# A change to a kernel

A Trainium2 kernel in Tile for eight cores. Each change is traced through the code before it is run; then its result is given, and at the end why.

## The inputs

From the reference program:

~~~python
D_MODEL = 1024
BATCH = 1
SEQ = 512
DEPTH = 2
N_ATT_HEADS = 8
HEAD_DIM = 64
ATT_W = N_ATT_HEADS * HEAD_DIM
N_IDX_HEADS = 4
IDX_DIM = HEAD_DIM
INDEX_TOPK_MAX = 256
Q_BLOCK = 128
D_SSM = D_MODEL
SSM_HEAD_DIM = 64
N_SSM_HEADS = D_SSM // SSM_HEAD_DIM
N_GROUPS = 2
D_STATE = 128
CONV_K = 4
CHUNK = 128
CONV_CH = D_SSM + 2 * N_GROUPS * D_STATE
ROPE_THETA = 10000.0
EPS = 1e-6
NEG = -1e30
IN_SIZES = (ATT_W, HEAD_DIM, HEAD_DIM, ATT_W,
            N_IDX_HEADS * IDX_DIM, IDX_DIM, N_IDX_HEADS,
            D_SSM, CONV_CH, N_SSM_HEADS,
            D_MODEL, D_MODEL)
N_IN = sum(IN_SIZES)
kernel_name = 'hybrid_dsa_ssd_gated_merge_adaln'
_drawn_inputs = setup_float32
def setup_float32(seed: int = 0) -> dict:
    key = jax.random.key(0)
    ks = jax.random.split(key, 16)
    f32 = jnp.float32
    x = jax.random.normal(ks[0], (BATCH, SEQ, D_MODEL), f32)
    c = jax.random.normal(ks[1], (BATCH, D_MODEL), f32)
    w_ada = jax.random.normal(ks[2], (DEPTH, D_MODEL, 3 * D_MODEL), f32) * (0.5 * D_MODEL ** -0.5)
    b_ada = jax.random.normal(ks[3], (DEPTH, 3 * D_MODEL), f32) * 0.02
    norm_g = 1.0 + 0.05 * jax.random.normal(ks[4], (DEPTH, D_MODEL), f32)
    w_in = jax.random.normal(ks[5], (DEPTH, D_MODEL, N_IN), f32) * D_MODEL ** -0.5
    conv_w = jax.random.normal(ks[6], (DEPTH, CONV_K, CONV_CH), f32) * CONV_K ** -0.5
    conv_b = jax.random.normal(ks[7], (DEPTH, CONV_CH), f32) * 0.02
    dt0 = jnp.exp(jax.random.uniform(ks[8], (DEPTH, N_SSM_HEADS), f32, math.log(1e-3), math.log(1e-1)))
    dt_bias = dt0 + jnp.log(-jnp.expm1(-dt0))
    a_log = jnp.log(jax.random.uniform(ks[9], (DEPTH, N_SSM_HEADS), f32, 1.0, 16.0))
    d_skip = 1.0 + 0.1 * jax.random.normal(ks[10], (DEPTH, N_SSM_HEADS), f32)
    ssm_norm_g = 1.0 + 0.05 * jax.random.normal(ks[11], (DEPTH, D_SSM), f32)
    w_branch_a = jax.random.normal(ks[12], (DEPTH, ATT_W, D_MODEL), f32) * ATT_W ** -0.5
    w_branch_s = jax.random.normal(ks[13], (DEPTH, D_SSM, D_MODEL), f32) * D_SSM ** -0.5
    w_out = jax.random.normal(ks[14], (DEPTH, D_MODEL, D_MODEL), f32) * D_MODEL ** -0.5
    final_g = 1.0 + 0.05 * jax.random.normal(ks[15], (D_MODEL,), f32)
    return {'x': x, 'c': c, 'w_ada': w_ada, 'b_ada': b_ada, 'norm_g': norm_g, 'w_in': w_in,
            'conv_w': conv_w, 'conv_b': conv_b, 'dt_bias': dt_bias, 'a_log': a_log, 'd_skip': d_skip,
            'ssm_norm_g': ssm_norm_g, 'w_branch_a': w_branch_a, 'w_branch_s': w_branch_s,
            'w_out': w_out, 'final_g': final_g}
def setup_float32(seed=0):
    import zlib
    import numpy as np
    out = dict(_drawn_inputs(seed))
    spreads = {}
    factors = {'b_ada': 2.943, 'norm_g': 3.164, 'conv_b': 8.0, 'd_skip': 3.542, 'ssm_norm_g': 4.864}
    for name, (base, spread) in spreads.items():
        noise = np.random.default_rng([zlib.crc32(name.encode()), seed]).standard_normal(out[name].shape)
        drawn = base * np.exp(spread * noise) if base else spread * noise
        out[name] = __import__('jax').numpy.asarray(drawn.astype(out[name].dtype))
    for name, factor in factors.items():
        out[name] = (out[name] * factor).astype(out[name].dtype)
    return out
def setup_inputs():
    return {k: jnp.asarray(v).astype(jnp.bfloat16) for k, v in setup_float32(0).items()}
~~~

## The kernel

This version passes the check below. Parts that the changes do not touch are left out, as marked.

~~~python
import numpy as np
import ml_dtypes
from concourse import mybir, bass
A = mybir.AluOpType
F = mybir.ActivationFunctionType
AX = mybir.AxisListType
BF = mybir.dt.bfloat16
F32 = mybir.dt.float32
F32R = mybir.dt.float32r
G8 = [list(range(8))]
def input_shard_spec():
    s = ("core_a", "core_b", "hbm")
    return {"x": (None, s, None), "w_ada": (None, None, s)}
def _tables():
    L, hd = 512, 64
    inv = 10000.0 ** (-np.arange(0, hd, 2, dtype=np.float32) / hd)
    ang = np.arange(L, dtype=np.float32)[:, None] * inv.astype(np.float32)[None, :]
    ang = np.concatenate([ang, ang], -1)
    cos, sin = np.cos(ang), np.sin(ang)
    sgn = np.concatenate([-np.ones(32), np.ones(32)]).astype(np.float32)
    rope = np.stack([cos, sin * sgn[None]], 1).astype(np.float32)
    ropeT = np.stack([cos.T, (sin * sgn[None]).T], 1)
# ... lines 23 to 31 left out
def kernel(tc, ins, outs):
    nc = tc.nc
    V, S, T, P, SY = nc.vector, nc.scalar, nc.tensor, nc.gpsimd, nc.sync
# ... lines 35 to 46 left out
    with ExitStack() as es:
# ... lines 48 to 50 left out
        pc = es.enter_context(tc.psum_pool(name="pc", bufs=4))
        pss = es.enter_context(tc.psum_pool(name="ps", bufs=4))
        es.enter_context(tc.manual_schedule(engines={mybir.EngineType.SP, mybir.EngineType.PE, mybir.EngineType.DVE, mybir.EngineType.Activation, mybir.EngineType.Pool}))
        def cps(name):
            return pc.tile([128, 512], F32, name=name, tag="c")
        def sps(name):
            return pss.tile([128, 512], F32, name=name, tag="s")
        def exchange(stream, *items):
            with tc.collective(replica_groups=G8, shared_outs=[d for d, *_ in items], sems=len(items), stream=stream) as cc:
                for i, (d, s_, kind, pat) in enumerate(items):
                    cc.remote_dma_broadcast_einops(d, s_, remote_sem=cc.sems[i], **{kind: pat})
                for i, (d, *_) in enumerate(items):
                    cc.wait_inc(cc.sems[i], 16, acquire=[d])
        AG = ("repeat", "R p f -> S p R f")
        A2A = ("rearrange", "R p (S f) -> S p R f")
        def load(dst, src, step):
            for k in range(0, dst.shape[1], step):
                SY.dma_start(out=dst[:, k:k + step], in_=src[:, k:k + step])
        def kp(src):
            return src.rearrange("(k p) n -> p k n", p=128)
        stg = cp.tile([72, 128], BF, name="stg")
        stb = cp.tile([48, 128], BF, name="stb")
        brow = cp.tile([1, 2, 3, 128], BF, name="brow")
        cst = cp.tile([128, 5, 128], BF, name="cst")
        warm = cp.tile([1, 8], F32, name="warm")
# ... lines 76 to 78 left out
        S.dma_start(out=cst[:, 0], in_=cst_d[:, 0, :])
        wada = [wp.tile([128, 8, 384], BF, name=f"wada{l}", tag="wo1", bufs=1) for l in range(2)]
        load(wada[0], kp(ins["w_ada"][0]), 4)
        xr = ap.tile([64, 1024], BF, name="xr", tag="fc", bufs=5)
        S.dma_start(out=xr[:], in_=ins["x"][0])
        identf_t = cp.tile([128, 128], F32, name="identf")
        S.dma_start(out=stg[8:24, :], in_=ins["norm_g"].rearrange("l (k p) -> (l k) p", p=128))
        S.dma_start(out=stg[24:72, :], in_=ins["b_ada"].rearrange("l (k p) -> (l k) p", p=128))
        S.dma_start(out=identf_t[:], in_=idf_d[:, :])
        S.dma_start(out=cst[:, 1:5], in_=cst_d[:, 1:5, :])
        grp = pid // 4
        offs = [pid * 128, 1024 + grp * 128, 1280 + grp * 128]
        hp = cp.tile([128, 3, 2, 2], BF, name="hp")
        rope = cp.tile([64, 2, 64], F32, name="rope")
        causal = cp.tile([128, 256], F32, name="causal")
        ropeT = cp.tile([64, 2, 512], F32, name="ropeT")
        W = [{}, {}]
        def load_loc(l, halves=(0, 1)):
            w = W[l]
            wl = kp(w_in[l])
            if 0 in halves:
                w["loc"] = wp.tile([128, 8, 468], BF, name="wloc", tag="wloc", bufs=1)
            for kh in halves:
                ks = slice(kh * 4, kh * 4 + 4)
                for c0, c1, o in ((0, 324, 1152), (324, 452, 512), (452, 468, 4036)):
                    SY.dma_start(out=w["loc"][:, ks, c0:c1], in_=wl[:, ks, o:o + c1 - c0])
        def load_bc(l):
            W[l]["bc"] = wp.tile([128, 8, 512], BF, name="wbc", tag="wbc", bufs=1)
            load(W[l]["bc"], kp(w_in[l])[:, :, 3524:4036], 4)
        def load_col(l, a, b):
            if a == 0:
                W[l]["col"] = wp.tile([128, 8, 640], BF, name="wcol", tag="wcol", bufs=1)
            for c0, o, n in [(0, 2500 + pid * 128, 128), (128, 1476 + pid * 128, 128), (256, pid * 64, 64), (320, 640 + pid * 64, 64),
                             (384, 4052 + pid * 128, 128), (512, 5076 + pid * 128, 128)][a:b]:
                load(W[l]["col"][:, :, c0:c0 + n], kp(w_in[l])[:, :, bass.ds(o, n)], 8 if l == 0 else 4)
        gscr = cp.tile([1, 8], F32, name="gscr")
        gscb = cp.tile([1, 8], BF, name="gscb")
        def gate_on(apx):
            SY.dma_start(out=gscr[0:1, 0:1] if apx.dtype == F32 else gscb[0:1, 0:2], in_=apx)
        def load_out(l, nm):
# ... lines 119 to 121 left out
            if nm == "o":
                ts = [ap.tile([128, 4, 1024], BF, name="wo0", tag="hall1"), wp.tile([128, 4, 1024], BF, name="wo1", tag="wo1", bufs=1)]
            else:
                ts = [wp.tile([128, nk, 1024], BF, name="w" + nm, tag="w" + nm, bufs=1)]
# ... lines 126 to 134 left out
        identf = identf_t[:]
        identb = cst[:, 0, :]
        u1b, t2b, negdup = cst[:, 1, :], cst[:, 2, :], cst[:, 3, :]
        onesf_t = cp.tile([128, 128], F32, name="onesf")
        P.memset(onesf_t[:], 1.0)
        onesf = onesf_t[:]
        maskz = cp.tile([128, 2, 256], BF, name="maskz")
        P.memset(maskz[:], 0.0)
        wz = maskz[:].rearrange("p a b -> p (a b)")
        zrow = cp.tile([1, 128], BF, name="zrow")
        V.memset(zrow[:], 0.0)
        onesb = cp.tile([1, 512], BF, name="onesb")
        V.memset(onesb[:], 1.0)
        def trans(dst_ps, src, ident):
            T.transpose(dst_ps, src, ident)
        pT = pc.tile([128, 128], BF, name="pT", tag="c")
        trans(pT[:, 0:8], stg[0:8, :], identb[0:8, 0:8])
        cT = cp.tile([128, 8], F32, name="cT")
        V.tensor_copy(cT[:], pT[:, 0:8])
        th = cp.tile([128, 8], F32, name="th")
        S.activation(th[:], cT[:], F.Tanh, scale=0.5)
        sc = cp.tile([128, 8], F32, name="sc")
        sqr = ap.tile([64, 1024], BF, name="sqr", tag="fc", bufs=5)
        ssq0 = cp.tile([64, 1], F32, name="ssq0")
# ... lines 159 to 161 left out
        schl = cp.tile([128, 8, 2], BF, name="schl")
        V.tensor_copy(schl[:, :, 0], sc[:])
        V.tensor_tensor(schl[:, :, 1], sc[:], schl[:, :, 0], A.subtract)
        xT_ps = pc.tile([128, 8, 64], BF, name="xT_ps", tag="c")
        for k in range(8):
            trans(xT_ps[:, k], xr[:, k * 128:(k + 1) * 128], identb[0:64, 0:64])
        xT = ap.tile([128, 8, 64], F32, name="xT", tag="xT", bufs=2)
        V.tensor_copy(xT[:], xT_ps[:])
        prB = cp.tile([128, 48], F32, name="prB")
        hpf = cp.tile([128, 3, 2, 2], F32, name="hpf")
        Dc = cp.tile([128, 2], F32, name="Dc")
        browh = cp.tile([1, 2, 3, 128], BF, name="browh")
        mhalf = cp.tile([128, 1], F32, name="mhalf")
        V.memset(mhalf[:], -0.5)
        def rs_bcast(ms_of, n, width, name):
            ms = ap.tile([64, width], F32, name=name + "ms", tag="ms")
            V.tensor_scalar(ms[:], ms_of, 1.0 / n, 1e-6, A.mult, A.add)
            rs = ap.tile([64, width], F32, name=name + "rs", tag="rs")
            P.tensor_tensor(rs[:], ms[:], mhalf[0:64, :].to_broadcast([64, width]), A.pow)
            return rs
        def bcast_rows(rs, width, name, mk=cps):
            rb = mk(name + "rb")
            for j in range(width):
                T.matmul(rb[:, j * 64:(j + 1) * 64], lhsT=rs[:, j:j + 1].to_broadcast([64, 128]), rhs=identf[0:64, 0:64], start=True, stop=True)
            return rb
        def warmup(n):
            wps = cps("wps")
            for _ in range(n):
                T.matmul(wps[:], lhsT=wz[:, 0:128], rhs=wz[:], start=True, stop=True)
        moda = []
        def small_loads():
            for i in range(3):
                SY.dma_start(out=stb[24 + i * 8:32 + i * 8, :], in_=conv_w.rearrange("l t c -> (l t) c")[:, bass.ds(offs[i], 128)])
                SY.dma_start(out=brow[0:1, :, i, :], in_=conv_b[:, bass.ds(offs[i], 128)].unsqueeze(0))
            for i, n in enumerate(("dt_bias", "a_log", "d_skip")):
                SY.dma_start(out=hp[:, i], in_=ins[n][:, bass.ds(pid * 2, 2)].unsqueeze(0).to_broadcast([128, 2, 2]))
            SY.dma_start(out=stb[0:16, :], in_=ins["ssm_norm_g"].rearrange("l (k p) -> (l k) p", p=128))
            SY.dma_start(out=stb[16:24, :], in_=ins["final_g"].rearrange("(k p) -> k p", p=128))
        def modulation(l):
            mps = pss.tile([128, 6], F32, name="mps", tag="s")
            for m in range(3):
                for k in range(8):
                    T.matmul(mps[:, m * 2:m * 2 + 2], lhsT=wada[l][:, k, m * 128:(m + 1) * 128], rhs=schl[:, k, :], start=(k == 0), stop=(k == 7))
            modl = cp.tile([128, 3], F32, name=f"modl{l}")
            V.tensor_reduce(modl[:], mps[:].rearrange("p (a b) -> p a b", b=2), axis=AX.X, op=A.add)
            if l == 0:
                gate_on(modl[0:1, 0:1])
            ma = cp.tile([128, 8, 3], F32, name=f"moda{l}")
            exchange("m", (ma[:], modl[:], *AG))
            moda.append(ma)
# ... lines 212 to 214 left out
        prT_ps = pc.tile([128, 72], BF, name="prT_ps", tag="c")
        trans(prT_ps[:], stg[:], identb[0:72, 0:72])
        prT = cp.tile([128, 72], F32, name="prT")
# ... lines 218 to 220 left out
        xh = ap.tile([128, 8, 64], F32, name="xh", tag="fc", bufs=5)
# ... lines 222 to 225 left out
        for hf in range(2):
# ... lines 227 to 229 left out
        mod = cp.tile([128, 2, 24], F32, name="mod")
        A1 = cp.tile([128, 2, 8], F32, name="A1")
        gate = cp.tile([128, 2, 8], F32, name="gate")
        def mod_finish(l):
            V.tensor_tensor(mod[:, l].rearrange("p (r m) -> p r m", m=3), moda[l][:],
                            prT[:, 24 + 24 * l:48 + 24 * l].rearrange("p (r m) -> p r m", m=3), A.add)
            V.scalar_tensor_tensor(A1[:, l], mod[:, l, 8:16], 1.0, prT[:, 8 + 8 * l:16 + 8 * l], A.add, A.mult)
            V.tensor_scalar(gate[:, l], mod[:, l, 16:24], 0.5, None, A.mult)
        def late_params():
            ps_ = pc.tile([128, 48], BF, name="prB_ps", tag="c")
            trans(ps_[:], stb[:], identb[0:48, 0:48])
            V.tensor_copy(hpf[:], hp[:])
            S.activation(hpf[:, 1], hpf[:, 1], F.Exp)
            V.tensor_copy(Dc[0:64, :], hpf[0:64, 2, :, 0])
            V.tensor_copy(Dc[64:128, :], hpf[64:128, 2, :, 1])
            V.tensor_scalar(browh[:], brow[:], 0.5, None, A.mult)
            V.tensor_scalar(hpf[:, 1], hpf[:, 1], -1.0, None, A.mult)
            prps.append(ps_)
        prps = []
        def late_params2():
            V.tensor_copy(prB[:, 0:24], prps[0][:, 0:24])
            V.tensor_scalar(prB[:, 24:48], prps[0][:, 24:48], 0.5, None, A.mult)
        def bc(apx):
            return apx.unsqueeze(2).to_broadcast([128, apx.shape[1], 64])
        def rowsum(dst, sq, ks):
            for k in ks:
                T.matmul(dst, lhsT=sq[:, k], rhs=onesf[:, 0:1] if sq.dtype == F32 else t2b[:, 127:128], start=(k == ks[0]), stop=(k == ks[-1]))
        def split_hl(src, dst):
            V.tensor_copy(dst[:, 0], src)
            V.tensor_tensor(dst[:, 1], src, dst[:, 0], A.subtract)
        def projT(ps_of, wt, cs, ks, rhs, np_, first=0, last=None):
            last = last or (lambda c, k: k == ks[-1])
            for c in cs:
                for k in ks:
                    T.matmul(ps_of(c), lhsT=wt(k, c * 128), rhs=rhs[:, 0:np_, k, :], start=(k == first), stop=last(c, k))
        dgs = {}
        def build_dg(l, i):
            dg = ap.tile([128, 4, 128], F32R if l == 0 else BF, name="dg", tag="dg", bufs=3)
            col = 24 + i * 8 + l * 4
            for t in range(4):
                if l == 0 and i != 2:
                    S.activation(dg[:, t], identf, F.Copy, scale=prB[:, col + t:col + t + 1])
                else:
                    P.tensor_scalar(dg[:, t], identf, prB[:, col + t:col + t + 1], None, A.mult)
            dgs[i] = dg
        xsum = [None]
        xdz = []
        TK = [[9, 4, 8, 1, 3, 0, 0, 0, 0], [3, 5, 8, 1, 3, 1, 1, 1, 1]]
        rs0 = None
        for l in range(2):
            hp_prec = l == 0
            AD = F32 if hp_prec else BF
            SD = F32R if hp_prec else BF
            npass = 2 if hp_prec else 1
            PW = 64 * npass
            w = W[l]
            hl = ap.tile([128, 2, 8, 64], BF, name="hl", tag="hl")
            if l == 0:
                h = ap.tile([128, 8, 64], F32, name="h", tag="fc", bufs=5)
                hli = ap.tile([128, 8, 2, 64], BF, name="hli", tag="fs", bufs=4)
# ... lines 290 to 299 left out
            else:
# ... lines 301 to 304 left out
                Q2 = ap.tile([2, 468], F32, name="Q2")
                S.activation(Q2[:], Qp[0:2, 0:468], F.Copy)
                ko = (4, 5, 6, 7, 0, 1, 2, 3)
                for k in ko:
                    if k == 1:
                        rb = bcast_rows(rs1, 1, "n1")
                    T.matmul(loc[:, 0:468], lhsT=hli[:, k].rearrange("p i f -> p (i f)"), rhs=w["loc"][:, k], start=(k == ko[0]), stop=(k == ko[-1]))
                Qs = cps("Qs")
                T.matmul(Qs[0:64, 0:468], lhsT=onesf[0:2, 0:64], rhs=Q2[:], start=True, stop=True)
                rbs = ap.tile([128, 64], F32, name="rbs", tag="rd")
# ... lines 315 to 318 left out
            hall = [ap.tile([128, 8, 8, 64], BF, name=f"hall{i}", tag=f"hall{i}") for i in range(npass)]
# ... lines 320 to 323 left out
            xz = ap.tile([128, 4, 2, 128], SD, name="xdz", tag="xdz")
# ... lines 325 to 331 left out
            def bcproj(cs):
                projT(lambda c: bcp[:, c * PW:(c + 1) * PW], lambda k, c0: w["bc"][:, k, c0:c0 + 128], cs, range(8), hl, npass)
            ll = ap.tile([64, 468], F32, name="ll", tag="fs", bufs=4)
            for c0, c1 in ((0, 320), (320, 468)):
                S.activation(ll[:, c0:c1], loc[64:128, c0:c1], F.Copy)
            def llsum(cs):
                V.tensor_tensor(ll[:, cs], ll[:, cs], loc[0:64, cs], A.add)
                if l == 1:
                    V.scalar_tensor_tensor(ll[:, cs], ll[:, cs], rs1[:], Qs[0:64, cs], A.mult, A.add)
            llsum(slice(0, 320))
            if l == 1:
                bcproj(range(4))
            def rope_rows(dst, src, nh, tag):
                s3 = src.rearrange("p (h d) -> p h d", d=64)
                B = ap.tile([64, nh, 64], F32, name="ropeB", tag=tag)
                V.tensor_tensor(dst, s3, rope[:, 0:1, :].to_broadcast([64, nh, 64]), A.mult)
                V.tensor_tensor(B[:, :, 0:32], s3[:, :, 32:64], rope[:, 1:2, 0:32].to_broadcast([64, nh, 32]), A.mult)
                V.tensor_tensor(B[:, :, 32:64], s3[:, :, 0:32], rope[:, 1:2, 32:64].to_broadcast([64, nh, 32]), A.mult)
                V.tensor_tensor(dst, dst, B[:], A.add)
            qk = ap.tile([64, 6, 64], F32, name="qk", tag="qk")
            rope_rows(qk[:, 0:5], ll[:, 0:320], 5, "ropeB5")
            V.tensor_copy(qk[:, 5], qk[:, 4])
            llsum(slice(320, 468))
            warmup(6)
            tp = cps("tp")
            trans(tp[:, 0:64], qk[:, 4:6].rearrange("p a b -> p (a b)"), identf[0:64, 0:64])
            trans(tp[:, 64:128], qk[:, 0:2].rearrange("p a b -> p (a b)"), identf[0:64, 0:64])
            trans(tp[:, 128:192], qk[:, 2:4].rearrange("p a b -> p (a b)"), identf[0:64, 0:64])
            def cmm(pp, i, ps, ks=range(8)):
                for k in ks:
                    T.matmul(pp[:], lhsT=w["col"][:, k, i * 128:(i + 1) * 128], rhs=hall[ps][:, :, k, :], start=(k == 0 and ps == 0), stop=(k == 7 and ps == npass - 1))
            def cproj(i, pp):
                for ps in range(npass):
                    cmm(pp, i, ps)
                return pp
            xsp = sps("xsp")
            if l == 1:
                warmup(1)
            cmm(xsp, 0, 0)
            wi = ap.tile([128, 4], F32, name="wi", tag="wi")
            dtl = ap.tile([128, 16], F32, name="dtl", tag="dtl")
            kvs = ap.tile([128, 128], AD, name="kvs", tag="kvs")
# ... lines 374 to 377 left out
            for hf in range(2):
                hs = slice(hf * 64, hf * 64 + 64)
                S.activation(kvs[hs, 64:128], ll[:, 388:452], F.Copy)
            kr = ap.tile([64, 2, 64], F32, name="kr", tag="kr")
            kiT = ap.tile([128, 64], F32, name="kiT", tag="kiT")
            V.tensor_copy(kiT[:], tp[:, 0:64])
            rope_rows(kr[:, 0:1], ll[:, 324:388], 1, "ropeB1")
            V.tensor_copy(kr[:, 1], kr[:, 0])
            qiT = ap.tile([128, 2, 64], F32, name="qiT", tag="qiT")
            V.tensor_copy(qiT[:].rearrange("p a b -> p (a b)"), tp[:, 64:192])
            kia = ap.tile([128, 8, 64], F32, name="kia", tag="kia")
            dta = ap.tile([128, 8, 2], F32, name="dta", tag="dta")
# ... lines 390 to 397 left out
            kva = ap.tile([128, 8, 128], AD, name="kva", tag="kva")
# ... lines 399 to 401 left out
            bcl = ap.tile([128, 256], AD, name="bcl", tag="bcl")
            bca = ap.tile([128, 8, 256], AD, name="bca", tag="big")
# ... lines 404 to 410 left out
            else:
                exchange("ki", *kix, bcx)
                gate_on(kva[0:1, 0, 0:2])
                for nm in "sao":
                    load_out(1, nm)
            def convin(i, src):
                xp = ap.tile([128, 515], SD, name=f"xp{i}", tag="xp", bufs=2)
                V.memset(xp[:, 0:3].bitcast(F32) if hp_prec else xp[:, 0:3], 0.0)
                S.activation(xp[:, 3:515] if i == 0 else xp[:, 3:515].rearrange("p (r f) -> p r f", f=64), src, F.Copy)
                return xp
            def conv(i, xp, odt):
                dg = dgs[i]
                cv = sps(f"cv{i}")
                for t in range(4):
                    T.matmul(cv[:], lhsT=dg[:, t], rhs=xp[:, t:t + 512], start=(t == 0), stop=False)
                T.matmul(cv[:], lhsT=browh[0:1, l, i], rhs=onesb[0:1, :], start=False, stop=True)
                tt = ap.tile([128, 512], F32, name="tt", tag="fs", bufs=4)
                S.activation(tt[:], cv[:], F.Tanh)
                o = ap.tile([128, 512], odt, name=f"cvo{i}", tag=f"cvo{i}")
                V.scalar_tensor_tensor(o[:], tt[:], 1.0, cv[:], A.add, A.mult)
                return o
# ... lines 432 to 437 left out
            if l == 0:
                bcproj(range(4))
                warmup(4)
                cmm(xsp, 0, 1)
            rl = []
            for b in range(2):
                r = ap.tile([128, 2, 256], F32, name="relu", tag="relu", bufs=2)
# ... lines 445 to 451 left out
            for hh in (0, 2, 1, 3):
                ns = ap.tile([128, 256], F32, name="score", tag="score", bufs=2)
# ... lines 454 to 458 left out
            if l == 0:
                late_params()
            if l == 0:
                gate_on(kvs[0:1, 0:1])
                load_col(0, 2, 3)
                load_col(0, 3, 4)
                gate_on(bcl[0:1, 0:1])
                SY.dma_start(out=ropeT[:], in_=ropeT_d[:, :, :])
                load_col(0, 1, 2)
# ... lines 468 to 471 left out
            ml = ap.tile([128, 128], F32, name="ml", tag="ml")
            tk = [score, 0]
            def topk(n):
                for _ in range(n):
                    i = tk[1] // 2
                    if tk[1] >= 31:
                        return
                    if tk[1] % 2 == 0:
                        V.max(ml[:, i * 8:i * 8 + 8], tk[0][:])
                    else:
                        nx = ap.tile([128, 256], F32, name="work", tag="work", bufs=2)
                        V.match_replace(nx[:], ml[:, i * 8:i * 8 + 8], tk[0][:], -3e38)
                        tk[0] = nx
                    tk[1] += 1
            tks = iter(TK[l])
            def topseg():
                topk(next(tks))
            dx = ap.tile([128, 4, 2], F32, name="dx", tag="dx")
# ... lines 490 to 492 left out
            da = ap.tile([128, 4, 2], F32, name="da", tag="da")
# ... lines 494 to 496 left out
            dw = ap.tile([128, 4, 2], F32, name="dw", tag="dw")
            V.tensor_scalar(dw[:], da[:], 2.0, None, A.add)
            V.reciprocal(dw[:], dw[:])
            dy = ap.tile([128, 4, 2], F32, name="dy", tag="dy")
            V.scalar_tensor_tensor(dy[:], da[:], 2.0, dw[:], A.mult, A.mult)
            for _ in range(2):
                ey = ap.tile([128, 4, 2], F32, name="ey", tag="ey")
                S.activation(ey[:], dy[:], F.Exp, scale=-1.0)
                topk(1)
                V.scalar_tensor_tensor(ey[:], da[:], 1.0, ey[:], A.add, A.mult)
                V.scalar_tensor_tensor(dy[:], ey[:], -1.0, dy[:], A.add, A.add)
            if l == 0:
                late_params2()
                for i in range(3):
                    build_dg(0, i)
            xp0 = convin(0, xsp[:])
            dt = ap.tile([128, 4, 2], F32, name="dt", tag="dt")
            V.scalar_tensor_tensor(dt[:], dx[:], 0.0, dy[:], A.max, A.add)
            adt = ap.tile([128, 4, 2], F32, name="adt", tag="adt")
            topk(1)
            V.tensor_tensor(adt[:], dt[:], hpf[:, 1, l].unsqueeze(1).to_broadcast([128, 4, 2]), A.mult)
            ahl = ap.tile([128, 2, 4, 2], BF, name="ahl", tag="ahl")
# ... lines 519 to 521 left out
            qp = cps("qp")
            cproj(2, qp)
            nap = cps("nap")
            for i in range(2):
                T.matmul(nap[:, 0:8], lhsT=t2b, rhs=ahl[:, i].rearrange("p c h -> p (c h)"), start=(i == 0), stop=(i == 1))
            T.matmul(nap[:, 8:16], lhsT=onesf, rhs=adt[:].rearrange("p c h -> p (c h)"), start=True, stop=True)
            qs = ap.tile([128, 512], BF, name="qs", tag="qs")
            tga = ap.tile([64, 512], F32, name="tga", tag="fs", bufs=4)
            S.activation(tga[:], qp[64:128, :], F.Tanh, scale=0.5)
            gsr = ap.tile([64, 512], AD, name="gsr", tag="mr", bufs=4)
            V.scalar_tensor_tensor(gsr[:], tga[:], 1.0, qp[64:128, :], A.add, A.mult)
            rot = ap.tile([64, 512], F32, name="rot", tag="fs", bufs=4)
            for hf in range(2):
                S.activation(rot[hf * 32:hf * 32 + 32, :], qp[32 - hf * 32:64 - hf * 32, :], F.Copy)
            q1 = ap.tile([64, 512], F32, name="q1", tag="fs", bufs=4)
            S.activation(q1[:], qp[0:64, :], F.Copy)
            nacs = ap.tile([128, 4, 2], F32, name="nacs", tag="nacs")
            V.tensor_scalar(nacs[:].rearrange("p c h -> p (c h)"), nap[:, 0:8], -1.0, None, A.mult)
            cd = ap.tile([128, 4, 2], F32, name="cd", tag="cd")
# ... lines 541 to 544 left out
            qall = ap.tile([128, 8, 64], BF, name="qall", tag="qall")
            gar = ap.tile([64, 8, 64], AD, name="gar", tag="gar")
# ... lines 547 to 550 left out
            E = []
            for hh in range(2):
                sg = cps("sg")
                e = ap.tile([128, 4, 128], F32, name="E", tag="ex", bufs=4)
# ... lines 555 to 570 left out
            def maskcalc():
                topk(31)
                mlB = ap.tile([64, 128], F32, name="mlB", tag="mlB")
                V.tensor_copy(mlB[:], ml[64:128, ::-1])
                V.tensor_tensor(mlB[:], mlB[:], ml[0:64, :], A.max)
                Tm = ap.tile([64, 1], F32, name="Tm", tag="Tm")
                V.tensor_reduce(Tm[:], mlB[:], axis=AX.X, op=A.min)
                Td = ap.tile([128, 1], F32, name="Td", tag="Td")
                for hf in range(2):
                    V.tensor_scalar(Td[hf * 64:hf * 64 + 64], Tm[:], -1e29, None, A.max)
                for hf in range(2):
                    V.tensor_scalar(maskz[hf * 64:hf * 64 + 64, hf], score[hf * 64:hf * 64 + 64], Td[hf * 64:hf * 64 + 64], None, A.is_lt)
            def masks():
                for g in range(4):
                    T.matmul(lgs[g][:], lhsT=negdup, rhs=maskz[:].rearrange("p a b -> p (a b)"), start=False, stop=True)
# ... lines 586 to 596 left out
            btp = pss.tile([128, 512], F32 if hp_prec else BF, name="btp", tag="s")
# ... lines 598 to 607 left out
            tt = ap.tile([128, 512], F32, name="tt", tag="fs", bufs=4)
            zc = ap.tile([128, 512], F32, name="zc", tag="fs", bufs=4)
# ... lines 610 to 612 left out
            cbs = ap.tile([128, 512], F32, name="cbs", tag="fs", bufs=4)
            S.activation(cbs[:], cb[:], F.Copy)
            bk = ap.tile([128, 3, 128], BF, name="bk", tag="bk")
            S.activation(bk[:].rearrange("p c n -> p (c n)"), btp[:, 0:384], F.Copy)
            X = ap.tile([128, 512], F32, name="X", tag="ex", bufs=4)
# ... lines 618 to 622 left out
            M = []
            for hh in range(2):
                m = ap.tile([128, 4, 128], SD, name="M", tag="mr", bufs=4)
# ... lines 626 to 628 left out
            sz = ap.tile([128, 512], F32, name="sz", tag="sz")
            if l == 1:
                P.tensor_tensor(sz[:], tt[:], zc[:], A.mult)
            xd2 = ap.tile([128, 4, 128], BF, name="xd2", tag="xd2")
# ... lines 633 to 641 left out
            def lgqk(g):
                lg = cps(f"lg{g}")
                for i in range(npass):
                    T.matmul(lg[:], lhsT=qall[:, 2 * g:2 * g + 2, :].rearrange("p a b -> p (a b)"), rhs=kall[i], start=(i == 0), stop=False)
                lgs.append(lg)
            glt = {}
            def glproj(i, passes):
                if i not in glt:
                    glt[i] = (ap.tile([128, 512], AD, name=f"tg{i}", tag="mr", bufs=4), sps(f"gp{i}"))
                for ps in passes:
                    cmm(glt[i][1], 3 + i, ps)
            def gltanh(i):
                S.activation(glt[i][0][:], glt[i][1][:], F.Tanh, scale=0.5)
# ... lines 655 to 672 left out
            for c in range(3):
                pn = ap.tile([128, 128], SD, name="pv", tag="pv", bufs=3)
# ... lines 675 to 691 left out
            y1 = ap.tile([128, 512], F32, name="y1", tag="fs", bufs=4)
# ... lines 693 to 696 left out
            yx = ap.tile([128, 384], F32, name="yx", tag="fs", bufs=4)
# ... lines 698 to 701 left out
            y2 = ap.tile([128, 512], F32, name="y2", tag="y2")
            V.scalar_tensor_tensor(y2[:], y1[:], 0.5, sz[:], A.mult, A.mult)
            yg = ap.tile([128, 8, 64], F32, name="yg", tag="yg")
# ... lines 705 to 714 left out
            gts = ap.tile([128, 2, 8, 64], AD, name="gts", tag="big")
            vv = ap.tile([128, 4, 64], AD, name="vv", tag="vv")
            sga = ap.tile([128, 4, 64], AD, name="sga", tag="sga")
# ... lines 718 to 722 left out
            yn = ap.tile([128, 8, 64], F32, name="yn", tag="fs", bufs=4)
            P.tensor_tensor(yn[:], yg[:], bc(prB[:, 8 * l:8 + 8 * l]), A.mult)
            pr, sms = [], []
            def softmax1(g):
                mx = ap.tile([128, 1], F32, name="mx", tag="mx", bufs=2)
                V.reduce_max(mx[:], lgs[g][:], axis=AX.X)
                V.tensor_scalar(mx[:], mx[:], -0.125, None, A.mult)
                p = ap.tile([128, 512], AD, name="p", tag="ex", bufs=4)
                sm = ap.tile([128, 1], F32, name="sm", tag="sm", bufs=2)
                S.activation(p[:], lgs[g][:], F.Exp, bias=mx[:], scale=0.125, accum_out=sm[:])
                pr.append(p)
                sms.append(sm)
            def softmax2(g):
                rc = ap.tile([128, 1], F32, name="rc", tag="rc", bufs=2)
                V.reciprocal(rc[:], sms[g][:])
                V.tensor_scalar(pr[g][:], pr[g][:], rc[:], None, A.mult)
            m2 = ap.tile([128, 512], F32, name="m2", tag="y2")
            def yspart(hf):
                ysp = sps("ysp")
                projT(lambda c: ysp[:, (c - hf * 4) * PW:(c - hf * 4 + 1) * PW], w["s"], range(hf * 4, hf * 4 + 4), range(8), ynhl, npass)
                pv4 = ysp[:, 0:4 * PW].rearrange("p (c i f) -> p c i f", i=npass, f=64)
                src = pv4[:, :, 0]
                if npass == 2:
                    t_ = ap.tile([128, 4, 64], F32, name="gtmp", tag="fs", bufs=4)
                    S.activation(t_[:], pv4[:, :, 0], F.Copy)
                    V.tensor_tensor(t_[:], t_[:], pv4[:, :, 1], A.add)
                    src = t_[:]
                V.scalar_tensor_tensor(m2[:, hf * 256:hf * 256 + 256].rearrange("p (c f) -> p c f", f=64), gts[:, 1, hf * 4:hf * 4 + 4], 1.0, src, A.add, A.mult)
            og = ap.tile([128, 4, 64], F32, name="og", tag="og")
            oghl = ap.tile([128, 2, 4, 64], BF, name="oghl", tag="oghl")
            pts, ptps = [], []
            def ptrans(g):
                ptp = pc.tile([128, 512], AD, name="ptp", tag="c")
                for t in range(4):
                    trans(ptp[:, t * 128:(t + 1) * 128], pr[g][:, t * 128:(t + 1) * 128], idl)
                ptps.append(ptp)
            def ptcopy(g):
                pt = ap.tile([128, 512], AD, name="pt", tag="mr", bufs=4)
                if g % 2:
                    V.tensor_copy(pt[:], ptps[g][:])
                else:
                    S.activation(pt[:], ptps[g][:], F.Copy)
                pts.append(pt)
            def pvmul(g):
                gl = slice(g * 128, g * 128 + 128)
                for t in range(4):
                    T.matmul(op[:, gl], lhsT=vv[:, t], rhs=pts[g][:, t * 128:(t + 1) * 128], start=(t == 0), stop=(t == 3))
            def ogate(gs):
                for e in range(2):
                    es_ = slice(e * 64, e * 64 + 64)
                    V.scalar_tensor_tensor(og[es_, gs], op[:].rearrange("p (g e f) -> p g e f", e=2, f=64)[:, gs, e], 0.5, sga[es_, gs], A.mult, A.mult)
                V.tensor_copy(oghl[:, 0, gs], og[:, gs])
                if npass == 2:
                    V.tensor_tensor(oghl[:, 1, gs], og[:, gs], oghl[:, 0, gs], A.subtract)
            ynhl = ap.tile([128, 2, 8, 64], BF, name="ynhl", tag="ynhl")
            def ynorm():
                yb = bcast_rows(yrs, 2, f"y{l}", sps)
                ybs = ap.tile([128, 128], F32, name="ybs", tag="work", bufs=2)
                S.activation(ybs[:], yb[:, 0:128], F.Copy)
                for g in range(2):
                    gs = slice(g * 4, g * 4 + 4)
                    P.tensor_tensor(yn[:, gs], yn[:, gs], ybs[:, g * 64:g * 64 + 64].unsqueeze(1).to_broadcast([128, 4, 64]), A.mult)
            def ysplit():
                for g in range(2):
                    gs = slice(g * 4, g * 4 + 4)
                    S.activation(ynhl[:, 0, gs], yn[:, gs], F.Copy)
                    if npass == 2:
                        P.tensor_tensor(ynhl[:, 1, gs], yn[:, gs], ynhl[:, 0, gs], A.subtract)
# ... lines 791 to 793 left out
            ysq = ap.tile([128, 8, 64], AD, name="ysq", tag="fs", bufs=4)
            S.activation(ysq[:], yg[:], F.Square)
            yss = sps("yss")
# ... lines 797 to 801 left out
            for g in range(2):
                rowsum(yss[0:64, g:g + 1], ysq, range(g * 4, g * 4 + 4))
            yrs = rs_bcast(yss[0:64, 0:2], 512, 2, f"y{l}")
            if l == 0:
                gltanh(1)
# ... lines 807 to 813 left out
            ynorm()
# ... lines 815 to 821 left out
            if l == 0:
                glproj(0, range(npass))
                gltanh(0)
                exchange("g", (gts[:, 0], glt[0][0][:], *A2A))
            if l == 0:
                mod_finish(1)
                shl = ap.tile([128, 8, 2], BF, name="shl")
                split_hl(mod[:, 1, 0:8], shl[:].rearrange("p k i -> p i k"))
            op = pss.tile([64, 512], F32, name="op", tag="s")
# ... lines 831 to 849 left out
            mg = ap.tile([128, 8, 64], F32, name="mg", tag="fc", bufs=5)
            mghl = ap.tile([128, 2, 8, 64], BF, name="mghl", tag="mghl")
            xn = ap.tile([128, 8, 64], F32, name="xT", tag="xT", bufs=2)
            xsq = ap.tile([128, 8, 64], F32 if l == 0 else BF, name="xsq", tag="fc", bufs=5)
# ... lines 854 to 869 left out
            if l == 1:
                fh = ap.tile([128, 8, 64], F32, name="fh", tag="fc", bufs=5)
            def xoc(c):
                return xo[c // 4][:, (c % 4) * PW:(c % 4 + 1) * PW]
            if l == 0:
                Qp = cps("Qp")
                def qmm(a, b):
                    for k in range(a, b):
                        T.matmul(Qp[0:2, 0:468], lhsT=shl[:, k], rhs=W[1]["loc"][:, k], start=(k == 0), stop=(k == 7))
# ... lines 879 to 881 left out
            def xo3(hf):
                return xo[hf][:, 0:4 * PW].rearrange("p (c i f) -> p c i f", i=npass, f=64)
            ksl = [slice(0, 4), slice(4, 8)]
            xus = [ap.tile([128, 4, 64], F32, name=f"xu{hf}", tag="fs", bufs=4) for hf in range(2)]
            if l == 0:
                xts = [ap.tile([128, 4, 64], F32, name=f"xt{hf}", tag="fs", bufs=4) for hf in range(2)]
                for hf in range(2):
                    S.activation(xts[hf][:], xo3(hf)[:, :, 0], F.Copy)
            for hf in range(2):
                src = xo3(hf)[:, :, 0]
                if l == 0:
                    V.tensor_tensor(xts[hf][:], xts[hf][:], xo3(hf)[:, :, 1], A.add)
                    src = xts[hf][:]
                V.tensor_tensor(xus[hf][:], src, bc(gate[:, l, ksl[hf]]), A.mult)
                (V if hf else P).tensor_tensor(xn[:, ksl[hf]], xus[hf][:], xT[:, ksl[hf]], A.add)
                S.activation(xsq[:, ksl[hf]], xn[:, ksl[hf]], F.Square)
            xsum[0] = xs2[0:64, 0:1]
            xT = xn
            if l == 0:
                xh = ap.tile([128, 8, 64], F32, name="xh", tag="fc", bufs=5)
                hli = ap.tile([128, 8, 2, 64], BF, name="hli", tag="fs", bufs=4)
                for hf in (0, 1):
                    (V if hf else P).tensor_tensor(xh[:, ksl[hf]], xn[:, ksl[hf]], bc(A1[:, 1, ksl[hf]]), A.mult)
                S.activation(hli[:, ksl[0], 0], xh[:, ksl[0]], F.Copy)
                V.tensor_copy(hli[:, ksl[1], 0], xh[:, ksl[1]])
                V.tensor_tensor(hli[:, ksl[1], 1], xh[:, ksl[1]], hli[:, ksl[1], 0], A.subtract)
                V.tensor_tensor(hli[:, ksl[0], 1], xh[:, ksl[0]], hli[:, ksl[0], 0], A.subtract)
# ... lines 909 to 918 left out
        for half in range(2):
            cols = slice(half * 512, half * 512 + 512)
            orow = ap.tile([64, 512], BF, name="orow", tag="relu", bufs=2)
# ... lines 922 to 925 left out
            oall = ap.tile([64, 8, 512], BF, name="oall", tag=f"hall{half}")
# ... lines 927 to 929 left out
~~~

## The check

Each version is built for the chip and then run in the instruction-level simulator with its race detector on. The run must end, and the outputs must be finite and agree with the reference within bounds. A version can fail by a data race, a semaphore race, a deadlock, NaN or inf, wrong values, a read of memory that it has not written, or a refusal by the build. The simulator fills memory that was never written with NaN and refuses most reads of bytes that still belong to an earlier tile. Tile gives a tile its slot at its first write; tiles of one tag take their slots in the order in which the code first writes them, while other ready work may be reordered; a deadlock over slots is found when the kernel is built.

## Change 1, to the kernel above

~~~diff
--- before.py
+++ after.py
@@ -236,19 +236,19 @@
             V.scalar_tensor_tensor(A1[:, l], mod[:, l, 8:16], 1.0, prT[:, 8 + 8 * l:16 + 8 * l], A.add, A.mult)
             V.tensor_scalar(gate[:, l], mod[:, l, 16:24], 0.5, None, A.mult)
         def late_params():
-            ps_ = pc.tile([128, 48], BF, name="prB_ps", tag="c")
+            ps_ = pss.tile([128, 48], BF, name="prB_ps", tag="s")
             trans(ps_[:], stb[:], identb[0:48, 0:48])
+            prps.append(ps_)
+        prps = []
+        def late_params2():
+            V.tensor_scalar(prB[:, 24:48], prps[0][:, 24:48], 0.5, None, A.mult)
+            V.tensor_copy(prB[:, 0:24], prps[0][:, 0:24])
             V.tensor_copy(hpf[:], hp[:])
             S.activation(hpf[:, 1], hpf[:, 1], F.Exp)
             V.tensor_copy(Dc[0:64, :], hpf[0:64, 2, :, 0])
             V.tensor_copy(Dc[64:128, :], hpf[64:128, 2, :, 1])
             V.tensor_scalar(browh[:], brow[:], 0.5, None, A.mult)
             V.tensor_scalar(hpf[:, 1], hpf[:, 1], -1.0, None, A.mult)
-            prps.append(ps_)
-        prps = []
-        def late_params2():
-            V.tensor_copy(prB[:, 0:24], prps[0][:, 0:24])
-            V.tensor_scalar(prB[:, 24:48], prps[0][:, 24:48], 0.5, None, A.mult)
         def bc(apx):
             return apx.unsqueeze(2).to_broadcast([128, apx.shape[1], 64])
         def rowsum(dst, sq, ks):
@@ -267,7 +267,7 @@
             dg = ap.tile([128, 4, 128], F32R if l == 0 else BF, name="dg", tag="dg", bufs=3)
             col = 24 + i * 8 + l * 4
             for t in range(4):
-                if l == 0 and i != 2:
+                if l == 0 and i == 1:
                     S.activation(dg[:, t], identf, F.Copy, scale=prB[:, col + t:col + t + 1])
                 else:
                     P.tensor_scalar(dg[:, t], identf, prB[:, col + t:col + t + 1], None, A.mult)
@@ -304,9 +304,9 @@
                 rs1 = rs_bcast(xsum[0], 1024, 1, "n1")
                 Q2 = ap.tile([2, 468], F32, name="Q2")
                 S.activation(Q2[:], Qp[0:2, 0:468], F.Copy)
-                ko = (4, 5, 6, 7, 0, 1, 2, 3)
+                ko = range(8)
                 for k in ko:
-                    if k == 1:
+                    if k == 5:
                         rb = bcast_rows(rs1, 1, "n1")
                     T.matmul(loc[:, 0:468], lhsT=hli[:, k].rearrange("p i f -> p (i f)"), rhs=w["loc"][:, k], start=(k == ko[0]), stop=(k == ko[-1]))
                 Qs = cps("Qs")
@@ -332,13 +332,13 @@
             def bcproj(cs):
                 projT(lambda c: bcp[:, c * PW:(c + 1) * PW], lambda k, c0: w["bc"][:, k, c0:c0 + 128], cs, range(8), hl, npass)
             ll = ap.tile([64, 468], F32, name="ll", tag="fs", bufs=4)
-            for c0, c1 in ((0, 320), (320, 468)):
+            for c0, c1 in ((256, 468), (0, 256)):
                 S.activation(ll[:, c0:c1], loc[64:128, c0:c1], F.Copy)
             def llsum(cs):
                 V.tensor_tensor(ll[:, cs], ll[:, cs], loc[0:64, cs], A.add)
                 if l == 1:
                     V.scalar_tensor_tensor(ll[:, cs], ll[:, cs], rs1[:], Qs[0:64, cs], A.mult, A.add)
-            llsum(slice(0, 320))
+            llsum(slice(256, 468))
             if l == 1:
                 bcproj(range(4))
             def rope_rows(dst, src, nh, tag):
@@ -348,13 +348,23 @@
                 V.tensor_tensor(B[:, :, 0:32], s3[:, :, 32:64], rope[:, 1:2, 0:32].to_broadcast([64, nh, 32]), A.mult)
                 V.tensor_tensor(B[:, :, 32:64], s3[:, :, 0:32], rope[:, 1:2, 32:64].to_broadcast([64, nh, 32]), A.mult)
                 V.tensor_tensor(dst, dst, B[:], A.add)
+            def rope_dup(dst, src, tag):
+                Aa = ap.tile([64, 64], F32, name="ropeA", tag="ropeA1")
+                B = ap.tile([64, 64], F32, name="ropeB", tag=tag)
+                V.tensor_tensor(Aa[:], src, rope[:, 0, :], A.mult)
+                V.tensor_tensor(B[:, 0:32], src[:, 32:64], rope[:, 1, 0:32], A.mult)
+                V.tensor_tensor(B[:, 32:64], src[:, 0:32], rope[:, 1, 32:64], A.mult)
+                V.tensor_tensor(dst, Aa[:].unsqueeze(1).to_broadcast([64, 2, 64]), B[:].unsqueeze(1).to_broadcast([64, 2, 64]), A.add)
             qk = ap.tile([64, 6, 64], F32, name="qk", tag="qk")
-            rope_rows(qk[:, 0:5], ll[:, 0:320], 5, "ropeB5")
-            V.tensor_copy(qk[:, 5], qk[:, 4])
-            llsum(slice(320, 468))
-            warmup(6)
+            rope_dup(qk[:, 4:6], ll[:, 256:320], "ropeB1")
+            warmup(4 if l == 0 else 3)
+            tk_ps = sps("tk")
+            trans(tk_ps[:, 0:64], qk[:, 4:6].rearrange("p a b -> p (a b)"), identf[0:64, 0:64])
+            kiT = ap.tile([128, 64], F32, name="kiT", tag="kiT")
+            S.activation(kiT[:], tk_ps[:, 0:64], F.Copy)
+            llsum(slice(0, 256))
+            rope_rows(qk[:, 0:4], ll[:, 0:256], 4, "ropeB5")
             tp = cps("tp")
-            trans(tp[:, 0:64], qk[:, 4:6].rearrange("p a b -> p (a b)"), identf[0:64, 0:64])
             trans(tp[:, 64:128], qk[:, 0:2].rearrange("p a b -> p (a b)"), identf[0:64, 0:64])
             trans(tp[:, 128:192], qk[:, 2:4].rearrange("p a b -> p (a b)"), identf[0:64, 0:64])
             def cmm(pp, i, ps, ks=range(8)):
@@ -365,9 +375,7 @@
                     cmm(pp, i, ps)
                 return pp
             xsp = sps("xsp")
-            if l == 1:
-                warmup(1)
-            cmm(xsp, 0, 0)
+            cmm(xsp, 0, 0, range(8 if l == 0 else 4))
             wi = ap.tile([128, 4], F32, name="wi", tag="wi")
             dtl = ap.tile([128, 16], F32, name="dtl", tag="dtl")
             kvs = ap.tile([128, 128], AD, name="kvs", tag="kvs")
@@ -379,10 +387,7 @@
                 hs = slice(hf * 64, hf * 64 + 64)
                 S.activation(kvs[hs, 64:128], ll[:, 388:452], F.Copy)
             kr = ap.tile([64, 2, 64], F32, name="kr", tag="kr")
-            kiT = ap.tile([128, 64], F32, name="kiT", tag="kiT")
-            V.tensor_copy(kiT[:], tp[:, 0:64])
-            rope_rows(kr[:, 0:1], ll[:, 324:388], 1, "ropeB1")
-            V.tensor_copy(kr[:, 1], kr[:, 0])
+            rope_dup(kr[:], ll[:, 324:388], "ropeB1")
             qiT = ap.tile([128, 2, 64], F32, name="qiT", tag="qiT")
             V.tensor_copy(qiT[:].rearrange("p a b -> p (a b)"), tp[:, 64:192])
             kia = ap.tile([128, 8, 64], F32, name="kia", tag="kia")
@@ -437,8 +442,12 @@
                                  rhs=kia[b * 64:b * 64 + 64, hf * 4:hf * 4 + 4].rearrange("p r f -> p (r f)"), start=True, stop=True)
             if l == 0:
                 bcproj(range(4))
-                warmup(4)
+                qp = cps("qp")
+                cmm(qp, 2, 0)
+                late_params()
                 cmm(xsp, 0, 1)
+            else:
+                cmm(xsp, 0, 0, range(4, 8))
             rl = []
             for b in range(2):
                 r = ap.tile([128, 2, 256], F32, name="relu", tag="relu", bufs=2)
@@ -457,7 +466,9 @@
                 V.tensor_tensor(b3, b3, b4[:, :, 1], A.add)
                 exchange("ki", bcx)
             if l == 0:
-                late_params()
+                late_params2()
+                for i in range(3):
+                    build_dg(0, i)
             if l == 0:
                 gate_on(kvs[0:1, 0:1])
                 load_col(0, 2, 3)
@@ -505,10 +516,6 @@
                 topk(1)
                 V.scalar_tensor_tensor(ey[:], da[:], 1.0, ey[:], A.add, A.mult)
                 V.scalar_tensor_tensor(dy[:], ey[:], -1.0, dy[:], A.add, A.add)
-            if l == 0:
-                late_params2()
-                for i in range(3):
-                    build_dg(0, i)
             xp0 = convin(0, xsp[:])
             dt = ap.tile([128, 4, 2], F32, name="dt", tag="dt")
             V.scalar_tensor_tensor(dt[:], dx[:], 0.0, dy[:], A.max, A.add)
@@ -519,8 +526,11 @@
             topk(1)
             split_hl(adt[:], ahl[:])
             topseg()
-            qp = cps("qp")
-            cproj(2, qp)
+            if l == 0:
+                cmm(qp, 2, 1)
+            else:
+                qp = cps("qp")
+                cproj(2, qp)
             nap = cps("nap")
             for i in range(2):
                 T.matmul(nap[:, 0:8], lhsT=t2b, rhs=ahl[:, i].rearrange("p c h -> p (c h)"), start=(i == 0), stop=(i == 1))
@@ -799,8 +809,14 @@
             softmax2(0)
             if l == 1:
                 ptrans(0)
+            if l == 0:
+                ysr = ap.tile([128, 2, 64], F32, name="ysr", tag="og")
+                V.tensor_reduce(ysr[:], ysq[:].rearrange("p (g k) f -> p g f k", g=2), axis=AX.X, op=A.add)
             for g in range(2):
-                rowsum(yss[0:64, g:g + 1], ysq, range(g * 4, g * 4 + 4))
+                if l == 0:
+                    rowsum(yss[0:64, g:g + 1], ysr, [g])
+                else:
+                    rowsum(yss[0:64, g:g + 1], ysq, range(g * 4, g * 4 + 4))
             yrs = rs_bcast(yss[0:64, 0:2], 512, 2, f"y{l}")
             if l == 0:
                 gltanh(1)
@@ -811,6 +827,8 @@
                 exchange("g", (gts[:, 0], glt[0][0][:], *A2A))
             softmax1(2)
             softmax2(1)
+            if l == 0:
+                glproj(0, (0,))
             ynorm()
             ptrans(1)
             ptcopy(0)
@@ -820,7 +838,7 @@
             ptcopy(1)
             softmax2(3)
             if l == 0:
-                glproj(0, range(npass))
+                glproj(0, (1,))
                 gltanh(0)
                 exchange("g", (gts[:, 0], glt[0][0][:], *A2A))
             if l == 0:
@@ -893,19 +911,20 @@
                     V.tensor_tensor(xts[hf][:], xts[hf][:], xo3(hf)[:, :, 1], A.add)
                     src = xts[hf][:]
                 V.tensor_tensor(xus[hf][:], src, bc(gate[:, l, ksl[hf]]), A.mult)
-                (V if hf else P).tensor_tensor(xn[:, ksl[hf]], xus[hf][:], xT[:, ksl[hf]], A.add)
+                (V if hf or l == 0 else P).tensor_tensor(xn[:, ksl[hf]], xus[hf][:], xT[:, ksl[hf]], A.add)
                 S.activation(xsq[:, ksl[hf]], xn[:, ksl[hf]], F.Square)
+                if l == 0 and hf == 0:
+                    xh = ap.tile([128, 8, 64], F32, name="xh", tag="fc", bufs=5)
+                    hli = ap.tile([128, 8, 2, 64], BF, name="hli", tag="hli")
+                    P.tensor_tensor(xh[:, 0:4], xn[:, 0:4], bc(A1[:, 1, 0:4]), A.mult)
+                    S.activation(hli[:, 0:4, 0], xh[:, 0:4], F.Copy)
+                    P.tensor_tensor(hli[:, 0:4, 1], xh[:, 0:4], hli[:, 0:4, 0], A.subtract)
             xsum[0] = xs2[0:64, 0:1]
             xT = xn
             if l == 0:
-                xh = ap.tile([128, 8, 64], F32, name="xh", tag="fc", bufs=5)
-                hli = ap.tile([128, 8, 2, 64], BF, name="hli", tag="fs", bufs=4)
-                for hf in (0, 1):
-                    (V if hf else P).tensor_tensor(xh[:, ksl[hf]], xn[:, ksl[hf]], bc(A1[:, 1, ksl[hf]]), A.mult)
-                S.activation(hli[:, ksl[0], 0], xh[:, ksl[0]], F.Copy)
-                V.tensor_copy(hli[:, ksl[1], 0], xh[:, ksl[1]])
-                V.tensor_tensor(hli[:, ksl[1], 1], xh[:, ksl[1]], hli[:, ksl[1], 0], A.subtract)
-                V.tensor_tensor(hli[:, ksl[0], 1], xh[:, ksl[0]], hli[:, ksl[0], 0], A.subtract)
+                V.tensor_tensor(xh[:, 4:8], xn[:, 4:8], bc(A1[:, 1, 4:8]), A.mult)
+                V.tensor_copy(hli[:, 4:8, 0], xh[:, 4:8])
+                V.tensor_tensor(hli[:, 4:8, 1], xh[:, 4:8], hli[:, 4:8, 0], A.subtract)
             else:
                 rowsum(xsum[0], xsq, range(8))
                 fps = [None, None]
~~~

### Trace

1. The hunks, in order.
 - `late_params`/`late_params2`: `prB_ps` moves from tag "c" to tag "s"; the `hpf`, `Dc`, `browh` work moves into `late_params2`.
 - `build_dg`: i=0 of layer 0 goes from ScalarE to Pool.
 - `ko`: becomes 0..7, with `rb` built at k=5.
 - `ll`: columns 256:468 come first, 0:256 second.
 - `rope_dup`, `qk`, `tk_ps`: new tag "ropeA1", one more "s" bank, `kiT` now written by ScalarE, `warmup` counts altered.
 - `xsp`: layer 1 split into k 0..3 and 4..7.
 - `kr`: built by `rope_dup`.
 - `qp`: for layer 0 allocated early, pass 0 issued before `late_params()`, pass 1 at the old place.
 - `late_params2` and `build_dg` move ahead of the gated loads.
 - `ysr`: tag "og"; a reduction before `rowsum`.
 - `glproj(0, ...)`: split in two.
 - Tail of layer 0: `xn` half 0 on VectorE, `hli` under the new tag "hli", half 0 of `xh` and `hli` inside the loop.

2. `late_params`. Does anything read `hpf`, `Dc` or `browh` before the moved writes? The printed readers are `adt` (`hpf[:, 1, l]`) and `conv` (`browh`), both reached after the new call of `late_params2`, which precedes `dx`. `build_dg` reads `prB[:, col...]` with col from 24, written by the first line of `late_params2`. The `prps.append(ps_)` happens before `prps[0]`. The transpose reads `stb`; the call placing `small_loads` is left out, so nothing is concluded on that DMA's place.

3. The bank of `prB_ps`. Could its first write wait on a bank whose reader sits behind it? On PE it follows `cmm(qp, 2, 0)`. `tk_ps` is released by `S.activation(kiT[:], tk_ps[:, 0:64], F.Copy)`, which needs only the transpose before it. Of the printed holders at that point, `xsp` is the one waiting on later PE work, `cmm(xsp, 0, 1)`. That is one of four "s" banks, so no cycle follows from the printed lines. The index and `bcp` allocations are left out.

4. `build_dg` with i=0 on Pool: `P.tensor_scalar(dg[:, t], identf, prB[...])` has all operands in SBUF. The Trainium skill bars GpSimd from PSUM. Three "dg" slots serve i=0,1,2. Closed.

5. `ko`: `start` at k=0, `stop` at k=7, each k once; `rb` at k=5 writes its own bank. Two open groups in different banks do not clear each other's bits, since the Trainium skill gives the zero region on its PSUM page as the bank written.

6. `ll`. Are all columns complete before use? `llsum(slice(256, 468))` covers `ki` at 256:320, 320:324, 324:388, 388:452 and 452:468. `llsum(slice(0, 256))` precedes `rope_rows(qk[:, 0:4], ll[:, 0:256], 4, ...)`. Together they cover 468 columns without overlap, so no column is added twice.

7. `rope_dup`: src [64,64], `rope[:, 0, :]` [64,64], and both broadcasts match `dst` [64,2,64]. The sign table is used as in `rope_rows`. The tag "ropeB1" serves two tiles per layer, all on VectorE in code order. `tp[:, 0:64]` is no longer written, and the remaining printed reader of `tp`, the `qiT` copy, takes 64:192; `kiT` comes from `tk_ps`, written by its transpose first.

8. Layer 1 `xsp`: first trip k=0 has `start`, k=3 neither flag, and in the second call k=4 has `start` false and k=7 has `stop` (ps=0, npass=1). Eight products, one group. Sound.

9. Layer 0 `qp`. Which weight columns does `cmm(qp, 2, 0)` read? `lhsT=w["col"][:, k, i * 128:(i + 1) * 128]` with i=2 gives columns 256:384 for every k from 0 to 7. Who writes them? In `load_col` the list entries are index 2, `(256, pid * 64, 64)`, for 256:320, and index 3, `(320, 640 + pid * 64, 64)`, for 320:384. The calls with those indices are `load_col(0, 2, 3)` and `load_col(0, 3, 4)`.

10. Where do they stand? After `late_params2()` and the `build_dg` loop, behind `gate_on(kvs[0:1, 0:1])`. The new `cmm(qp, 2, 0)` stands after `bcproj(range(4))`, before the `rl = []` loop, so earlier in the code. Formerly the only layer 0 reader was `cproj(2, qp)`, after the loads. Tile builds its dependencies from the order of accesses: the loads now become writes after a read, and wait for the matmuls. Nothing makes the matmuls wait for them.

11. Could those bytes hold something valid? `wcol` has `bufs=1` and its own tag, and this is its first tile, so nothing printed wrote 256:384 before. `xsp` uses only 0:128, from index 0, whose call is unseen. An unseen second load of the same columns would duplicate the two printed calls; no printed line suggests one. First trip: k=0 loads a 128x128 stationary operand of unwritten bytes, NaN in the simulator; k=3 and k=7 do the same. The result accumulates into `qp`, and the later `cmm(qp, 2, 1)` adds to it with `start` false, so it would not be cleared.

12. The remaining places. `ysr` is [128,2,64] from `ysq` grouped g of 4; `rowsum(..., ysr, [g])` has start and stop true, and `og` is first written afterwards in tag "og". `glproj(0, (0,))` then `(1,)` reuses `glt[0]`; start falls at pass 0 k=0, stop at pass 1 k=7. In the tail, `xh[:, 0:4]` follows `xn[:, 0:4]`, and half 1 is written after the loop; `A1[:, 1]` comes from `mod_finish(1)` earlier. Tag "hli" adds 2 KiB per partition; the total cannot be formed.

13. Weighing: step 9 to 11 is met on every schedule, since PE order and the recorded dependencies put the read before the write. The other places show no fault. The forecast is a read of weight columns of `wcol` that have never been written, in layer 0's early `qp` pass; NaN downstream would be only its consequence.

Verdict before the run: it reads memory that it has not written, or goes out of bounds (chance of passing: 5 in 100).

### Result

The version read memory that it had not written, or went out of bounds.

~~~text
concourse.bass_interp.WorkerFailure: Worker process crashed during simulation: 1 (exit code 1), 3 (exit code 1), 4 (exit code 1), 5 (exit code 1), 6 (exit code 1), 7 (exit code 1), 8 (exit code 1)
Worker 1 raised RuntimeError: Attempt to read data for sbuf tensor wcol_246 (id: 44) accessed memory that's uninitialized
(The other workers' errors are in this exception's `raised`, and on stderr.)
~~~

## Trying a fix

Steps 9 to 11 found it: worker 1's uninitialized `wcol_246` is layer 0's `wcol`, read by `cmm(qp, 2, 0)`. The other workers' texts are not shown. The repair must record the loads of columns 256:384 before that read; moving them keeps the early pass.

~~~diff
--- before.py
+++ after.py
@@ -443,4 +443,7 @@
             if l == 0:
                 bcproj(range(4))
+                gate_on(kvs[0:1, 0:1])
+                load_col(0, 2, 3)
+                load_col(0, 3, 4)
                 qp = cps("qp")
                 cmm(qp, 2, 0)
@@ -471,7 +474,4 @@
                     build_dg(0, i)
             if l == 0:
-                gate_on(kvs[0:1, 0:1])
-                load_col(0, 2, 3)
-                load_col(0, 3, 4)
                 gate_on(bcl[0:1, 0:1])
                 SY.dma_start(out=ropeT[:], in_=ropeT_d[:, :, :])
~~~

Both loads now precede `cmm(qp, 2, 0)`, so its matmuls wait for them. PE waits on SP, whose gate needs only `kvs`, likely complete before its exchange, so no cycle appears. No tile or byte is added. Left-out lines could still hide a second fault: the slots of "s" with `tk_ps`, or the load behind the earlier `glproj(0, (0,))`. These weigh less than the closed fault. Chance of passing: 80 in 100.

The patched version passed the check.

The pass confirms that the early read now follows its loads; the patched version was not run on a chip. The patch cures the fault and keeps the early `qp` pass. It gives up an overlap: on PE, `late_params()` and `cmm(xsp, 0, 1)` now queue behind matmuls that wait for the loads. "gate needs only `kvs`" is too narrow: the gate also rewrites `gscr[0:1, 0:1]`, after `gate_on(modl[0:1, 0:1])`. "likely complete" guessed at left-out lines.

## Why change 1 failed

The rule is that Tile derives dependencies from the traced order of accesses: a load traced after a read becomes a write that waits for it. Before the change, `cproj(2, qp)`, traced after both loads, was the only printed layer 0 reader of these columns, and that order protected it.

A chip would be harmed too (not run): the stationary operand would hold stale SBUF bytes, and `cmm(qp, 2, 1)` adds to that result, giving wrong `qp`.

The trace in hindsight. The forecast before the run was right, and steps 9 to 11 decided it; they hold. Step 11 left one doubt, an unseen second load of the same columns. The report of unwritten bytes, and the pass after only the gate and these two loads were moved, settle that no unseen load had written all the columns read. Steps 2 and 3 rested on left-out lines (`small_loads`, the index and `bcp` banks), and step 12 left the space total unformed; the patched version keeps those parts of the change and passed, so the check found no fault in them.

To carry over. When a read is moved ahead of other code in a Tile kernel, or a write is moved behind it, work out the exact part of the tile that is read and find, for each piece, the write that fills it earlier in the code; a write traced later is ordered after the read, not before it.
